# A change to a kernel

A Trainium2 kernel in Tile. Each change is traced through the code before it is run; then its result is given, and at the end why.

## The inputs

From the reference program:

~~~python
D_MODEL = 2048
BATCH = 1
SEQ = 256
DEPTH = 1
MEM_LEN = 256
N_BRANCH = 4
MIX_WIDTH = D_MODEL // 4
NSA_HEAD_DIM = 64
NSA_HEADS = MIX_WIDTH // NSA_HEAD_DIM
NSA_KV_GROUPS = 2
NSA_GQA = NSA_HEADS // NSA_KV_GROUPS
NSA_N_BRANCH = 3
NSA_CMP_LEN = 32
NSA_CMP_STRIDE = 16
NSA_SEL_BLOCK = 64
NSA_N_SEL = 16
NSA_WINDOW = 512
NSA_Q_BLOCK = 128
NSA_FORCE_SCORE = 1e6
HGRN_HEAD_DIM = 128
HGRN_HEADS = MIX_WIDTH // HGRN_HEAD_DIM
HGRN_CHUNK = 64
HGRN_F_MIN = 1e-6
POOL_WINDOWS = (2, 4, 8, 16)
POOL_GROUPS = 4
POOL_GROUP_DIM = MIX_WIDTH // POOL_GROUPS
SG_CHUNK = 128
SG_HEADS = 4
SG_HEAD_DIM = MIX_WIDTH // SG_HEADS
X_HEADS = 4
X_HEAD_DIM = 128
X_WIDTH = X_HEADS * X_HEAD_DIM
D_FF = 5632
CONV_WIDTH = 3
LN_EPS = 1e-5
NEG_INF = -1e30
DEEPNORM_ALPHA = (2 * DEPTH) ** 0.25
DEEPNORM_BETA = (8 * DEPTH) ** -0.25
W_IN_COLS = sum(IN_SPLITS)
kernel_name = 'hybrid_nsa_hgrn2_pool_sgu_deepnorm'
~~~

The reference program's inputs, by name, type and shape:

~~~text
x: float32 [1, 256, 2048]
mem: float32 [1, 256, 2048]
w_in: float32 [1, 2048, 13080]
nsa_cmp_pos: float32 [1, 2, 32, 64]
nsa_cmp_w: float32 [1, 2, 32, 64, 64]
hgrn_lb_logits: float32 [1, 512]
hgrn_norm_g: float32 [1, 512]
pool_w: float32 [1, 4, 128, 128]
pool_scale: float32 [1, 512]
sg_ln_g: float32 [1, 512]
sg_ln_b: float32 [1, 512]
sg_w: float32 [1, 4, 128, 128]
sg_b: float32 [1, 4, 128]
w_branch: float32 [1, 4, 512, 2048]
w_mix_out: float32 [1, 2048, 2048]
ln_mix_g: float32 [1, 2048]
ln_mix_b: float32 [1, 2048]
mem_ln_g: float32 [2048]
mem_ln_b: float32 [2048]
xattn_q: float32 [1, 2048, 512]
xattn_k: float32 [1, 2048, 512]
xattn_v: float32 [1, 2048, 512]
xattn_o: float32 [1, 512, 2048]
ln_x_g: float32 [1, 2048]
ln_x_b: float32 [1, 2048]
ffn_in: float32 [1, 2048, 11264]
ffn_conv_w: float32 [1, 3, 5632]
ffn_conv_b: float32 [1, 5632]
ffn_out: float32 [1, 5632, 2048]
ln_ffn_g: float32 [1, 2048]
ln_ffn_b: float32 [1, 2048]
~~~

## The kernel

This version passes the check below. Parts that the changes do not touch are left out, as marked.

~~~python
from contextlib import ExitStack
import numpy as np
import concourse.bass as bass
import concourse.tile as tile
from concourse import mybir
from concourse._compat import with_exitstack
F32 = mybir.dt.float32
F32R = mybir.dt.float32r
AF = mybir.ActivationFunctionType
ALU = mybir.AluOpType
AX = mybir.AxisListType
P = 128
T = 256
D = 2048
FF = 5632
EPS = 1e-5
ALPHA = 2.0 ** 0.25
NEG = -1e32
C_ID = 0
C_D0 = 128
C_D1 = 256
C_DC = 512
C_RM = 544
C_EPS = 545
C_MEMG = 546
C_MEMB = 562
C_MIXG = 578
C_MIXB = 594
C_LXG = 610
C_LXB = 626
C_PSC = 642
C_CW = 646
C_CB = 778
C_POS = 822
C_SEL = 886
C_END = 1014
LEVELS = (64, 32, 16, 8, 4, 2, 1)
CH_F, CH_Q, CH_I, CH_G = "hf", "hq", "hi", "hg"
@with_exitstack
def trunk_kernel(ctx: ExitStack, tc: tile.TileContext, A, out: bass.AP):
    nc = tc.nc
    ctx.enter_context(tc.manual_schedule())
    p_raw = ctx.enter_context(tc.tile_pool(name="raw", bufs=3))
    p_wh = ctx.enter_context(tc.tile_pool(name="wh", bufs=4))
    p_wl = ctx.enter_context(tc.tile_pool(name="wl", bufs=4))
    p_g = ctx.enter_context(tc.tile_pool(name="g", bufs=32))
    p_h = ctx.enter_context(tc.tile_pool(name="h", bufs=8))
    p_c = ctx.enter_context(tc.tile_pool(name="c", bufs=1))
    p_s = ctx.enter_context(tc.tile_pool(name="s", bufs=8))
    p_mm = ctx.enter_context(tc.tile_pool(name="mm", bufs=4, space=bass.MemoryType.PSUM))
    p_sd = ctx.enter_context(tc.tile_pool(name="sd", bufs=4, space=bass.MemoryType.PSUM))
    uid = [0]
    def nm(s):
        uid[0] += 1
        return f"{s}_{uid[0]}"
    def g_tile(shape, dt=F32, s="g"):
        return p_g.tile(shape, dt, tag="g", name=nm(s))
    def h_tile(shape, dt=F32, s="h"):
        return p_h.tile(shape, dt, tag="h", name=nm(s))
    def s_tile(n, s="s"):
        return p_s.tile([P, n], F32, tag=f"s{n}", name=nm(s))
    def mm_ps(s="mm"):
        return p_mm.tile([P, 512], F32, tag="mm", name=nm(s))
    def sd_ps(s="sd"):
        return p_sd.tile([P, 512], F32, tag="sd", name=nm(s))
    def rf(ap):
        return ap.bitcast(F32)
    V, S, G, PE = nc.vector, nc.scalar, nc.gpsimd, nc.tensor
    def split(h_out, l_out, src):
        S.copy(h_out, src)
        V.tensor_sub(l_out, src, rf(h_out))
    units = A["units"]
# ... lines 73 to 76 left out
    XT = []
    def issue_x(k0, n):
        r = xraw[k0 // 4]
        nc.sync.dma_start(r[:, k0 % 4:k0 % 4 + n, :], A["xT"][:, k0:k0 + n, :])
    def issue_dma():
        u = st["dma"]
        if u >= len(units):
            return
        src, n = units[u]
        if u < 4:
            xraw.append(g_tile([P, 4, T], s="xtraw"))
        r = p_raw.tile([P, 4, n], F32, tag="raw", name=nm("raw"))
        rr = r.rearrange("p a n -> p (a n)")
        if u == 0:
            issue_x(0, 1)
            for q in range(4):
                nc.sync.dma_start(rr[:, q * n:(q + 1) * n], src[:, q * n:(q + 1) * n])
                if q < 3:
                    issue_x(q + 1, 1)
        else:
            if u < 4:
                issue_x(4 * u, 4)
            nc.sync.dma_start(rr, src)
        raws[u] = r
        st["dma"] += 1
    def prep_one():
        i = st["prep"]
        u, hh = divmod(i, 2)
        if u >= len(units):
            return
        while st["dma"] <= u:
            issue_dma()
        n = units[u][1]
        r = raws[u]
        wh = p_wh.tile([P, 2, n], F32R, tag="wh", name=nm("wh"))
        wl = p_wl.tile([P, 2, n], F32R, tag="wl", name=nm("wl"))
        if i < 8:
            x2 = g_tile([P, 2, 2, T], F32R, s="xT")
            XT.append(x2)
            step_ = 1 if i < 2 else 2
            for q in range(0, 2, step_):
                split(x2[:, q:q + step_, 0, :], x2[:, q:q + step_, 1, :], xraw[u][:, 2 * hh + q:2 * hh + q + step_, :])
                split(wh[:, q:q + step_, :], wl[:, q:q + step_, :], r[:, 2 * hh + q:2 * hh + q + step_, :])
        else:
            split(wh, wl, r[:, 2 * hh:2 * hh + 2, :])
        preps[i] = (wh, wl)
        st["prep"] += 1
        if hh == 1:
            del raws[u]
            issue_dma()
    cur = [0]
    def next_half(ahead=2):
        i = cur[0]
        cur[0] += 1
        prep_to(i + ahead)
        return preps.pop(i)
    def prep_to(i):
        while st["prep"] <= min(i, 2 * len(units) - 1):
            prep_one()
    active = []
    def step():
        for gen in list(active):
            try:
                next(gen)
            except StopIteration:
                active.remove(gen)
    def drain():
        while active:
            step()
    def tm_half(ps, X, hb, nk, w, t):
        wh, wl = w
        n = wh.shape[2]
        for j in range(2):
            first = hb == 0 and j == 0
            last = hb == nk // 2 - 1 and j == 1
            xh = X[hb][:, j, 0, t * P:(t + 1) * P]
            xl = X[hb][:, j, 1, t * P:(t + 1) * P]
            PE.matmul(ps[:, :n], xh, wh[:, j, :], start=first, stop=False)
            PE.matmul(ps[:, :n], xh, wl[:, j, :], start=False, stop=False)
            PE.matmul(ps[:, :n], xl, wh[:, j, :], start=False, stop=last)
    def skewed(parts, evac):
        base = cur[0]
        ws = [next_half(min(2, len(parts) - 1 - k)) for k in range(len(parts))]
        for t in range(2):
            for k, (ps, X, hb, nk, ev) in enumerate(parts):
                tm_half(ps[t], X, hb, nk, ws[k], t)
                if ev is not None:
                    evac(ps[t], ev, t)
                if t == 1:
                    prep_to(base + len(parts) + k)
                step()
    def chunk_tm(X, nk, evac):
        ps = [mm_ps(), mm_ps()]
        for hb in range(nk // 2):
            w = next_half()
            for t in range(2):
                tm_half(ps[t], X, hb, nk, w, t)
            if hb == nk // 2 - 1:
                evac(ps)
            step()
    def chunk_fm(X, nk, evac, alloc=None):
        ps = [(alloc or mm_ps)() for _ in range(4)]
        for hb in range(nk // 2):
            wh, wl = next_half()
            for c in range(4):
                for j in range(2):
                    first = hb == 0 and j == 0
                    last = hb == nk // 2 - 1 and j == 1
                    x2 = X[hb][:, j, :, :].rearrange("p a t -> p (a t)")
                    if first:
                        PE.matmul(ps[c], wh[:, j, c * P:(c + 1) * P], x2, start=True, stop=False)
                    PE.matmul(ps[c][:, :T], wl[:, j, c * P:(c + 1) * P], X[hb][:, j, 0, :], start=False, stop=False)
                    if not first:
                        PE.matmul(ps[c], wh[:, j, c * P:(c + 1) * P], x2, start=False, stop=last)
            if hb == nk // 2 - 1:
                evac(ps)
            step()
    def fm_sum(dst, ps, scale=1.0, shape=None):
        tmp = h_tile([P, T], s="fmt")
        S.activation(tmp, ps[:, T:], AF.Copy, scale=scale)
        src, t2 = ps[:, :T], tmp[:, :]
        if shape is not None:
            src, t2 = shape(src), shape(t2)
        V.scalar_tensor_tensor(dst, src, scale, t2, op0=ALU.mult, op1=ALU.add)
    cst = p_c.tile([P, C_END], F32, tag="cst", name="cst")
    ident = cst[:, C_ID:C_ID + P]
    eps = cst[:, C_EPS:C_EPS + 1]
    def consts():
        yield
        yield
        G.dma_start(cst, A["cst"])
    def load(name, shape, s, pool=g_tile):
        t_ = pool(shape, s=s)
        G.dma_start(t_, A[name])
        return t_
    def load_row(name, n, s, pool=h_tile):
        t_ = pool([P, n], s=s)
        G.dma_start(t_, A[name].partition_broadcast(P))
        return t_
    BR = {}
    def br_alloc(n):
        BR[n] = [g_tile([P, 2, 2, T], F32R, s=f"br{n}") for _ in range(2)]
    done = set()
    hg = {}
    def hg_f(ps):
        fs = g_tile([P, 2, 512], s="hgf")
        for t in range(2):
            S.activation(fs[:, t, :], ps[t], AF.Sigmoid)
        hg["f"] = fs
    def hg_q(ps):
        hg["qk"] = [g_tile([P, 4, 2, P], s="qk") for _ in range(2)]
        for h in range(4):
            tmp = h_tile([P, T], s="fmt")
            S.copy(tmp, ps[h][:, T:])
            for t in range(2):
                V.tensor_add(hg["qk"][t][:, h, 1, :], ps[h][:, t * P:(t + 1) * P], tmp[:, t * P:(t + 1) * P])
        hg["q_ok"] = True
    def hg_i(ps):
        iv = g_tile([P, 2, 512], s="hgi")
        for t in range(2):
            S.copy(iv[:, t, :], ps[t])
        hg["i"] = iv
    def hg_g(ps):
        sg = g_tile([P, 2, 512], s="hgs")
        ng = load_row("norm_g", 512, "ng")
        for t in range(2):
            S.activation(sg[:, t, :], ps[t], AF.Silu)
            V.tensor_mul(sg[:, t, :], sg[:, t, :], ng)
        hg["sg"] = sg
    def hgrn():
        for _ in range(4):
            yield
        lg = load_row("lb_logits", 512, "lg")
        lbt = h_tile([P, 512], s="lb")
        oml = h_tile([P, 512], s="oml")
        hgm_raw = g_tile([P, 1024], s="hgmr")
        G.dma_start(hgm_raw, A["hgM"][:, 0:1024])
        hgm_raw2 = h_tile([P, 512], s="hgmr2")
        G.dma_start(hgm_raw2, A["hgM"][:, 640:1152])
        yield
        V.tensor_sub(lbt, lg, lg)
        S.activation(lbt, lbt, AF.Exp)
        V.reciprocal(oml, lbt)
        V.tensor_mul(lbt, lbt, oml)
        V.tensor_sub(lbt, lbt, lbt)
        V.tensor_scalar(oml, lbt, -1.0, 1.0, op0=ALU.mult, op1=ALU.add)
        hgm = g_tile([P, 1024], F32R, s="hgm")
        G.tensor_copy(hgm, hgm_raw)
        hgm2 = h_tile([P, 512], F32R, s="hgm2")
        G.tensor_copy(hgm2, hgm_raw2)
        hmask = load("hgmask", [P, 8, P], "hmask")
        yield
        while "f" not in hg:
            yield
        fs = hg["f"]
        lf = g_tile([P, 2, 512], s="lf")
        for t in range(2):
            f = fs[:, t, :]
            V.tensor_mul(f, f, oml)
            V.tensor_add(f, f, lbt)
            V.tensor_scalar(f, f, 1e-6, None, op0=ALU.max)
            S.activation(lf[:, t, :], f, AF.Ln)
            V.tensor_scalar(f, f, -1.0, 1.0, op0=ALU.mult, op1=ALU.add)
        yield
        lh = g_tile([P, 2, 512], F32R, s="lh")
        ll = g_tile([P, 2, 512], F32R, s="ll")
        for t in range(2):
            split(lh[:, t, :], ll[:, t, :], lf[:, t, :])
        while "q_ok" not in hg:
            yield
        qk = hg["qk"]
        for t in range(2):
            pt = sd_ps()
            for h in range(4):
                PE.transpose(pt[:, h * P:(h + 1) * P], fs[:, t, h * P:(h + 1) * P], ident)
            S.copy(qk[t][:, :, 0, :], pt.rearrange("p (h t) -> p h t", h=4))
            yield
        at = {}
        xs = {}
        def stage_a(h, t):
            x = g_tile([P, 8, P], s="X")
            for q in range(2):
                pe = sd_ps()
                for k, w in enumerate((lh, ll)):
                    c0 = t * P + q * 512
                    lhsT = w[:, t, h * P:(h + 1) * P]
                    rhs = hgm[:, c0:c0 + 512] if c0 + 512 <= 1024 else hgm2
                    PE.matmul(pe, lhsT, rhs, start=k == 0, stop=k == 1)
                S.activation(x[:, 4 * q:4 * q + 4, :], pe.rearrange("p (l t) -> p l t", l=4), AF.Exp)
            b = qk[t][:, h, :, :]
            ci, l0 = (0, 1) if t == 0 else (7, 0)
            V.tensor_mul(x[:, ci, :], x[:, ci, :], b[:, t, :])
            for n, m in enumerate(LEVELS):
                v = bass.AP(tensor=b.tensor, offset=b.offset, ap=[list(b.ap[0]), [2 * m, P // (2 * m)], [P + m, 2], [1, m]])
                xv = x[:, l0 + n, :].rearrange("p (b two m) -> p b two m", two=2, m=m)
                V.tensor_tensor(xv, xv, v, op=ALU.mult)
            xs[h, t] = (x, ci, l0)
        def stage_b(h, t):
            x, ci, l0 = xs[h, t]
            pm = g_tile([P, 8, P], s="Pm")
            for q in range(2):
                pp = sd_ps()
                for r in range(4):
                    n = 4 * q + r
                    o = pp[:, r * P:(r + 1) * P]
                    if n < 7:
                        PE.matmul(o, x[:, l0 + n, :], x[:, l0 + n, :], start=True, stop=True)
                    else:
                        PE.matmul(o, qk[t][:, h, 0, :], qk[t][:, h, 1, :], start=True, stop=True)
                V.tensor_mul(pm[:, 4 * q:4 * q + 4, :], pp.rearrange("p (l t) -> p l t", l=4), hmask[:, 4 * q:4 * q + 4, :])
            a = h_tile([P, 3, P], s="At") if t == 0 else at[h]
            at[h] = a
            V.tensor_reduce(out=a[:, t, :], in_=pm.rearrange("p l t -> p t l"), axis=AX.X, op=ALU.add)
            if t == 1:
                x0, c0, _ = xs[h, 0]
                pc = sd_ps()
                PE.matmul(pc[:, :P], x0[:, c0, :], x[:, ci, :], start=True, stop=True)
                S.copy(a[:, 2, :], pc[:, :P])
                del xs[h, 0], xs[h, 1]
        ot = [None, None]
        while "i" not in hg or "sg" not in hg:
            yield
        iv, sg = hg["i"], hg["sg"]
        on = g_tile([P, 2, 512], s="hgo")
        hss = s_tile(8, "hss")
        def stage_c(h):
            a = at[h]
            po = sd_ps()
            hs = slice(h * P, (h + 1) * P)
            PE.matmul(po[:, :P], a[:, 0, :], iv[:, 0, hs], start=True, stop=True)
            PE.matmul(po[:, P:2 * P], a[:, 2, :], iv[:, 0, hs], start=True, stop=False)
            PE.matmul(po[:, P:2 * P], a[:, 1, :], iv[:, 1, hs], start=False, stop=True)
            S.copy(on[:, :, hs], po[:, :2 * P].rearrange("p (t c) -> p t c", t=2))
            sq = h_tile([P, 2, P], s="sq")
            for t in range(2):
                S.activation(sq[:, t, :], on[:, t, hs], AF.Square, accum_out=hss[:, 2 * h + t:2 * h + t + 1])
# ... lines 353 to 362 left out
        hr = s_tile(8, "hr")
        V.tensor_scalar(hr, hss, 1.0 / P, EPS, op0=ALU.mult, op1=ALU.add)
        S.activation(hr, hr, AF.Sqrt)
        V.reciprocal(hr, hr)
        for t in range(2):
            for h in range(4):
                hs = slice(h * P, (h + 1) * P)
                V.scalar_tensor_tensor(on[:, t, hs], on[:, t, hs], hr[:, 2 * h + t:2 * h + t + 1], sg[:, t, hs], op0=ALU.mult, op1=ALU.mult)
        yield
        for t in range(2):
            pt = sd_ps()
            for h in range(4):
                PE.transpose(pt[:, h * P:(h + 1) * P], on[:, t, h * P:(h + 1) * P], ident)
            for q in range(2):
                o = BR[1][q]
                split(o[:, :, 0, t * P:(t + 1) * P], o[:, :, 1, t * P:(t + 1) * P],
                      pt[:, q * 256:(q + 1) * 256].rearrange("p (j t) -> p j t", j=2))
            yield
        done.add(1)
    ns = {}
    def ns_kv(ps):
# ... lines 384 to 388 left out
        for b in range(2):
            tmp = h_tile([P, T], s="fmt")
            S.copy(tmp, ps[2 + b][:, T:])
            for g in range(2):
                r = slice(64 * g, 64 * g + 64)
                V.tensor_add(kb[r, b, g, :], ps[2 + b][r, :T], tmp[r, :])
        ns["kc"], ns["vc"] = kc, vc
    def ns_q(ps):
        qt = g_tile([P, 4, T], s="nq")
        for j in range(4):
            fm_sum(qt[:, j, :], ps[j], scale=0.125)
        ns["q"] = qt
    def ns_v(ps):
        vp = ns["vp"]
        gs = s_tile(48, "gs")
        for t in range(2):
            pv = ps[t][:, :T].rearrange("p (b g e) -> p b g e", b=2, g=2)
            for g in range(2):
                S.copy(vp[:, t, :, g, 64 * g:64 * g + 64], pv[:, :, g, :])
            S.activation(gs[:, 24 * t:24 * t + 24], ps[t][:, T:T + 24], AF.Sigmoid)
        gv = gs[:, 0:24].rearrange("p (j n g) -> p j n g", j=4, n=3)[:, :, 0, :]
        V.tensor_scalar(gv, gv, cst[:, C_RM:C_RM + 1], None, op0=ALU.mult)
        ns["gs"] = gs
    def nsa_pre():
        ns["kb"] = g_tile([P, 2, 2, T], s="kb")
        G.memset(ns["kb"], 0.0)
        yield
        ns["vp"] = g_tile([P, 2, 2, 2, P], s="vp")
        G.memset(ns["vp"], 0.0)
        ns["kcb"] = p_c.tile([P, 2, 16], F32, tag="kcb", name="kcb")
        G.memset(ns["kcb"], 0.0)
        yield
# ... lines 421 to 506 left out
            sp = g_tile([P, 4, n], s="S")
# ... lines 508 to 531 left out
        def stage_t(j, t):
            sp = pr.pop((j, t))
            pt_s = g_tile([P, t + 1, 4, P], s="PT")
            for k in range(t + 1):
                pt = sd_ps()
                for n_ in range(4):
                    PE.transpose(pt[:, n_ * P:(n_ + 1) * P], sp[:, n_, k * P:(k + 1) * P], ident)
                if k == 0:
                    S.copy(pt_s[:, k, :, :], pt.rearrange("p (n t) -> p n t", n=4))
                else:
                    V.tensor_copy(pt_s[:, k, :, :], pt.rearrange("p (n t) -> p n t", n=4))
            pts[j, t] = pt_s
# ... lines 544 to 568 left out
    def pl_c(ps):
        c = g_tile([P, 2, 512], s="plc")
        for t in range(2):
            S.copy(c[:, t, :], ps[t])
        pl["c"] = c
# ... lines 574 to 603 left out
    def sg_v(ps):
        v = g_tile([P, 2, 512], s="sgv")
        for t in range(2):
            S.activation(v[:, t, :], ps[t], AF.Gelu_apprx_tanh)
        sgs["v"] = v
    def sg_u(ps):
        u = g_tile([P, 4, T], s="sgu")
        for c in range(4):
            fm_sum(u[:, c, :], ps[c])
        S.activation(u, u, AF.Gelu_apprx_tanh)
        sgs["u"] = u
    def sgu():
        while "v" not in sgs or 0 not in done:
            yield
        lng = load_row("sg_ln_g", 512, "slg")
        lnb = load_row("sg_ln_b", 512, "slb")
        wm = load("sg_wT", [P, 4, P], "wm", pool=h_tile)
        G.affine_select(out=wm, in_=wm, pattern=[[0, 4], [1, P]], compare_op=ALU.is_ge, fill=0.0, base=0, channel_multiplier=-1)
        v = sgs["v"]
        yield
        for t in range(2):
            stt = s_tile(6, "st6")
            V.bn_stats(stt, v[:, t, :])
            mv = s_tile(2, "mv")
            V.bn_aggr(mv, stt)
            rs = s_tile(1, "rs")
            S.activation(rs, mv[:, 1:2], AF.Sqrt, bias=eps)
            V.reciprocal(rs, rs)
            V.tensor_scalar(v[:, t, :], v[:, t, :], mv[:, 0:1], rs, op0=ALU.subtract, op1=ALU.mult)
            V.tensor_mul(v[:, t, :], v[:, t, :], lng)
            V.tensor_add(v[:, t, :], v[:, t, :], lnb)
            yield
        sb = h_tile([P, 4, P], s="sb")
        G.dma_start(sb, A["sg_b"].partition_broadcast(P))
        while "u" not in sgs:
            yield
        u = sgs["u"]
        br_alloc(3)
        yield
        for t in range(2):
            pv = sd_ps()
            for g in range(4):
                PE.matmul(pv[:, g * P:(g + 1) * P], v[:, t, g * P:(g + 1) * P], wm[:, g, :], start=True, stop=True)
# ... lines 647 to 649 left out
            for q in range(2):
                o = BR[3][q]
                split(o[:, :, 0, t * P:(t + 1) * P], o[:, :, 1, t * P:(t + 1) * P], tmp[:, 2 * q:2 * q + 2, :])
            yield
        done.add(3)
    active.append(consts())
    active.append(hgrn())
    chunk_tm(XT, 16, hg_f)
    chunk_fm(XT, 16, hg_q)
    chunk_tm(XT, 16, hg_i)
    active.append(nsa_pre())
    chunk_tm(XT, 16, hg_g)
    chunk_fm(XT, 16, ns_kv)
    active.append(nsa())
    chunk_tm(XT, 16, ns_v)
    chunk_fm(XT, 16, ns_q)
    chunk_tm(XT, 16, sg_v)
    active.append(sgu())
    chunk_fm(XT, 16, sg_u)
    active.append(pool_mix())
    chunk_tm(XT, 16, pl_c)
    MT = []
    def to_fm(tm, dst):
        for t in range(2):
            pt = sd_ps()
            for k in range(4):
                PE.transpose(pt[:, k * P:(k + 1) * P], tm[:, t, k * P:(k + 1) * P], ident)
            for q in range(2):
                o = dst[q]
                split(o[:, :, 0, t * P:(t + 1) * P], o[:, :, 1, t * P:(t + 1) * P],
                      pt[:, q * 256:(q + 1) * 256].rearrange("p (j t) -> p j t", j=2))
            yield
    def merge(dc, m, k, n):
        sig = g_tile([P, 2, 512], s="sig")
        def ev_gate(ps):
            for t in range(2):
                S.activation(sig[:, t, :], ps[t], AF.Sigmoid)
        def ev_y(ps):
            for t in range(2):
                if k == 0:
                    V.tensor_mul(m[:, t, :], ps[t], sig[:, t, :])
                else:
                    V.tensor_mul(sig[:, t, :], ps[t], sig[:, t, :])
                    V.tensor_add(m[:, t, :], m[:, t, :], sig[:, t, :])
        chunk_tm(XT, 16, ev_gate)
        while n not in done:
            step()
        chunk_tm(BR[n], 4, ev_y)
    for dc in range(4):
        m = g_tile([P, 2, 512], s="m")
        for k, n in enumerate((1, 0, 2, 3)):
            merge(dc, m, k, n)
        dst = [g_tile([P, 2, 2, T], F32R, s="mT") for _ in range(2)]
        MT += dst
        active.append(to_fm(m, dst))
    drain()
    def ln_stats(stt, t):
        mv = s_tile(2, "mv")
        V.bn_aggr(mv, stt[:, t, :, :].rearrange("p a b -> p (a b)"))
        rs = s_tile(1, "rs")
        S.activation(rs, mv[:, 1:2], AF.Sqrt, bias=eps)
        V.reciprocal(rs, rs)
        nmr = s_tile(1, "nmr")
        V.tensor_scalar(nmr, mv[:, 0:1], rs, -1.0, op0=ALU.mult, op1=ALU.mult)
        return rs, nmr
    def fm_ln(z, stt, cg, cb, dst):
        for t in range(2):
            rs, nmr = ln_stats(stt, t)
            S.activation(z[0][:, t, :], z[0][:, t, :], AF.Identity, bias=nmr, scale=rs)
            yield
            for n in range(4):
                if n < 3:
                    S.activation(z[n + 1][:, t, :], z[n + 1][:, t, :], AF.Identity, bias=nmr, scale=rs)
                pt = sd_ps()
                for k in range(4):
                    PE.transpose(pt[:, k * P:(k + 1) * P], z[n][:, t, k * P:(k + 1) * P], ident)
                full = h_tile([P, 4, P], s="lnf")
                for k in range(4):
                    c = 4 * n + k
                    V.tensor_scalar(full[:, k, :], pt[:, k * P:(k + 1) * P], cst[:, cg + c:cg + c + 1], cst[:, cb + c:cb + c + 1],
                                    op0=ALU.mult, op1=ALU.add)
                yield
                for q in range(2):
                    o = dst[2 * n + q]
                    split(o[:, :, 0, t * P:(t + 1) * P], o[:, :, 1, t * P:(t + 1) * P], full[:, 2 * q:2 * q + 2, :])
                yield
    def tm_ln(z, stt, t, gain, dst):
        gg, bb = gain
        rs, nmr = ln_stats(stt, t)
        def norm(n):
            h, r = divmod(n, 2)
            zz = z[n][:, t, :]
            S.activation(zz, zz, AF.Identity, bias=nmr, scale=rs)
            V.tensor_mul(zz, zz, gg[h][:, 512 * r:512 * r + 512])
            G.tensor_add(zz, zz, bb[h][:, 512 * r:512 * r + 512])
        norm(0)
        yield
        for n in range(4):
            if n < 3:
                norm(n + 1)
            pt = sd_ps()
            for k in range(4):
                PE.transpose(pt[:, k * P:(k + 1) * P], z[n][:, t, k * P:(k + 1) * P], ident)
            for q in range(2):
                o = dst[2 * n + q]
                split(o[:, :, 0, t * P:(t + 1) * P], o[:, :, 1, t * P:(t + 1) * P],
                      pt[:, q * 256:(q + 1) * 256].rearrange("p (j t) -> p j t", j=2))
            yield
    def load_gain(i):
        res = []
        for k in range(2):
            row = []
            for h in range(2):
                t_ = g_tile([P, 1024], s="gain")
                G.dma_start(t_, A["lnv"][2 * i + k, 1024 * h:1024 * h + 1024].partition_broadcast(P))
                row.append(t_)
            res.append(row)
        return res
    def new_x(k, s):
        return [g_tile([P, 2, 2, T], F32R, s=s) for _ in range(k)]
    MEMT = []
    def mem_gen():
        mt = []
        stt = s_tile(48, "stt")
        stv = stt.rearrange("p (t n s) -> p t n s", t=2, n=4)
        for n in range(4):
            t_ = g_tile([P, 2, 512], s="mem")
            G.dma_start(t_, A["memr"][n])
            mt.append(t_)
        yield
        yield
        for n in range(4):
            for t in range(2):
                V.bn_stats(stv[:, t, n, :], mt[n][:, t, :])
            yield
        MEMT.extend(new_x(8, "memT"))
        yield from fm_ln(mt, stv, C_MEMG, C_MEMB, MEMT)
    def residual(z, stv, done_t):
        def ev(ps, n, t):
            V.scalar_tensor_tensor(z[n][:, t, :], z[n][:, t, :], ALPHA, ps, op0=ALU.mult, op1=ALU.add)
            V.bn_stats(stv[:, t, n, :], z[n][:, t, :])
            if n == 3:
                done_t(t)
        return ev
    def residual_chunks(X, nk, z, stv, done_t):
        ev = residual(z, stv, done_t)
        nh = nk // 2
        todo = [(n, hb) for n in range(4) for hb in range(nh)]
        banks = {}
        for n, hb in todo[:-4]:
            if hb == 0:
                banks[n] = [mm_ps(), mm_ps()]
            w = next_half()
            for t in range(2):
                tm_half(banks[n][t], X, hb, nk, w, t)
            if hb == nh - 1:
                for t in range(2):
                    ev(banks[n][t], n, t)
            step()
        for n, hb in todo[-4:]:
            if n not in banks:
                banks[n] = [mm_ps(), mm_ps()]
        skewed([(banks[n], X, hb, nk, n if hb == nh - 1 else None) for n, hb in todo[-4:]], ev)
    def new_stats():
        stt = s_tile(48, "stt")
        return stt.rearrange("p (t n s) -> p t n s", t=2, n=4)
    z = []
    for n in range(4):
        t_ = g_tile([P, 2, 512], s="xr")
        G.dma_start(t_, A["xr"][n])
        z.append(t_)
    active.append(mem_gen())
    gain1 = load_gain(0)
    stv = new_stats()
    X1 = []
    def ln1(t):
        if t == 0:
            X1.extend(new_x(8, "x1T"))
        active.append(tm_ln(z, stv, t, gain1, X1))
    residual_chunks(MT, 16, z, stv, ln1)
    kt = g_tile([P, 4, T], s="kT")
    qx = g_tile([P, 4, T], s="qxT")
    def ev_to(dst):
        def ev(ps):
            for h in range(4):
                fm_sum(dst[:, h, :], ps[h])
        return ev
    chunk_fm(MEMT, 16, ev_to(kt))
    drain()
    chunk_fm(X1, 16, ev_to(qx))
    va = {}
    OX = new_x(2, "oxT")
    xscale = 128.0 ** -0.5
    def xattn():
        pps = []
        for t in range(2):
# ... lines 846 to 848 left out
            for q in range(2):
                sp = sd_ps()
                for r in range(2):
                    h = 2 * q + r
                    PE.matmul(sp[:, r * T:(r + 1) * T], qx[:, h, t * P:(t + 1) * P], kt[:, h, :], start=True, stop=True)
                V.tensor_reduce(out=mx[:, 2 * q:2 * q + 2], in_=sp.rearrange("p (r m) -> p r m", r=2), axis=AX.X, op=ALU.max)
                V.tensor_scalar(mx[:, 2 * q:2 * q + 2], mx[:, 2 * q:2 * q + 2], -xscale, None, op0=ALU.mult)
                for r in range(2):
                    h = 2 * q + r
                    S.activation(pr[:, h, :], sp[:, r * T:(r + 1) * T], AF.Exp, bias=mx[:, h:h + 1], scale=xscale, accum_out=sm[:, h:h + 1])
            V.reciprocal(sm, sm)
            for h in range(4):
                V.tensor_scalar(pr[:, h, :], pr[:, h, :], sm[:, h:h + 1], None, op0=ALU.mult)
            pps.append(pr)
            yield
        pvs = []
        for t in range(2):
            pr = pps[t]
            pt_s = g_tile([P, 2, 4, P], s="xPT")
            for k in range(2):
                pt = sd_ps()
                for h in range(4):
                    PE.transpose(pt[:, h * P:(h + 1) * P], pr[:, h, k * P:(k + 1) * P], ident)
                S.copy(pt_s[:, k, :, :], pt.rearrange("p (h t) -> p h t", h=4))
            pvs.append(pt_s)
            yield
        while "v" not in va:
            yield
        vx = va["v"]
        for t in range(2):
            po = sd_ps()
            for h in range(4):
                for k in range(2):
                    PE.matmul(po[:, h * P:(h + 1) * P], vx[:, k, h * P:(h + 1) * P], pvs[t][:, k, h, :], start=k == 0, stop=k == 1)
            for q in range(2):
                o = OX[q]
                split(o[:, :, 0, t * P:(t + 1) * P], o[:, :, 1, t * P:(t + 1) * P],
                      po[:, q * 256:(q + 1) * 256].rearrange("p (j t) -> p j t", j=2))
            yield
    def ev_v(ps):
        vx = g_tile([P, 2, 512], s="vx")
        for t in range(2):
            S.copy(vx[:, t, :], ps[t])
        va["v"] = vx
    active.append(xattn())
    chunk_tm(MEMT, 16, ev_v)
    gain2 = load_gain(1)
    stv2 = new_stats()
    drain()
    X2 = []
    def ln2(t):
        if t == 0:
            X2.extend(new_x(8, "x2T"))
        active.append(tm_ln(z, stv2, t, gain2, X2))
    residual_chunks(OX, 4, z, stv2, ln2)
    drain()
    for n in range(4):
        nc.sync.dma_start(A["x2"][n], z[n])
    UT = new_x(22, "uT")
    def ffn_gate(ps, c, gall):
        for k in range(4):
            f = 4 * c + k
            gt = h_tile([P, T + 2], s="gt")
            G.memset(gt[:, 0:2], 0.0)
            fm_sum(gt[:, 2:], ps[k])
            yield
            ac = h_tile([P, T], s="ac")
            cw = C_CW + 3 * f
            V.tensor_scalar(ac, gt[:, 0:T], cst[:, cw:cw + 1], cst[:, C_CB + f:C_CB + f + 1], op0=ALU.mult, op1=ALU.add)
            V.scalar_tensor_tensor(ac, gt[:, 1:T + 1], cst[:, cw + 1:cw + 2], ac, op0=ALU.mult, op1=ALU.add)
            V.scalar_tensor_tensor(ac, gt[:, 2:T + 2], cst[:, cw + 2:cw + 3], ac, op0=ALU.mult, op1=ALU.add)
            S.activation(gall[:, k, :], ac, AF.Silu)
            yield
    def ffn_up(ps, c, gall):
        for k in range(4):
            f = 4 * c + k
            u = h_tile([P, T], s="uf")
            fm_sum(u, ps[k])
            yield
            V.tensor_mul(u, u, gall[:, k, :])
            o = UT[f // 2]
            split(o[:, f % 2, 0, :], o[:, f % 2, 1, :], u)
            yield
    def ffn(c):
        gall = g_tile([P, 4, T], s="gall")
        chunk_fm(X2, 16, lambda ps: active.append(ffn_gate(ps, c, gall)))
        chunk_fm(X2, 16, lambda ps: active.append(ffn_up(ps, c, gall)), alloc=sd_ps)
    for c in range(11):
        ffn(c)
    drain()
    z = []
    for n in range(4):
        t_ = g_tile([P, 2, 512], s="xr2")
        G.dma_start(t_, A["x2"][n])
        z.append(t_)
    gain3 = load_gain(2)
    stv3 = new_stats()
    def ln3(t):
        def go():
            yield
            rs, nmr = ln_stats(stv3, t)
            for n in range(4):
                h, r = divmod(n, 2)
                zz = z[n][:, t, :]
                gg, bb = (gain3[k][h][:, 512 * r:512 * r + 512] for k in range(2))
                S.activation(zz, zz, AF.Identity, bias=nmr, scale=rs)
                V.tensor_mul(zz, zz, gg)
                (G if n % 2 else V).tensor_add(zz, zz, bb)
                nc.sync.dma_start(out[t * P:(t + 1) * P, n * 512:(n + 1) * 512], zz)
                yield
        active.append(go())
    residual_chunks(UT, 44, z, stv3, ln3)
    drain()
def _shape_constants():
    p = np.arange(P)
    s = np.arange(T)
    c = np.zeros((P, C_MEMG), np.float32)
    c[:, C_ID:C_ID + P] = np.eye(P)
    d0 = p[:, None] - s[None, :P]
    c[:, C_D0:C_D0 + P] = np.where(d0 >= 0, -d0, NEG)
    d1 = P + p[:, None] - s[None, :]
    c[:, C_D1:C_D1 + T] = np.where(d1 >= 0, -d1, NEG)
    for t in range(2):
        dc = P * t + p[:, None] - (16 * np.arange(15)[None, :] + 31)
        c[:, C_DC + 16 * t:C_DC + 16 * t + 15] = np.where(dc >= 0, -dc, NEG)
        c[:, C_DC + 16 * t + 15] = NEG
    c[:, C_RM] = p >= 31
    c[:, C_EPS] = EPS
    hm = np.zeros((P, 9, P), np.float32)
    u, t = p[:, None], p[None, :]
    hm[:, 0] = u > t
    hm[:, 8] = u <= t
# ... lines 981 to 989 left out
    for g, w in enumerate((2, 4, 8, 16)):
        src, dst = full[:, None], full[None, :]
        cnt = np.minimum(dst + 1, w).astype(np.float32)
        b = np.where((src <= dst) & (src > dst - w), np.float32(1.0) / cnt, 0.0).astype(np.float32)
        b = b - (src == dst)
        band[:, g, :T] = b[:P, :]
        band[:, g, T:] = b[P:, P:]
    vm = np.zeros((P, 4, P), np.float32)
    for j in range(4):
        for g in range(2):
            r = j * 32 + g * 16
            vm[r:r + 15, j, g * 64:g * 64 + 64] = 1.0
    return c, hm.reshape(P, 1152), mask, band, vm
def _units(w, cols):
    k = w.shape[0]
    return np.ascontiguousarray(w[:, cols].reshape(k // 512, 4, P, -1).transpose(0, 2, 1, 3))
def _layout(i):
    L = {}
# ... lines 1008 to 1011 left out
    b0, c0, d0, m0 = 1304, 3352, 3864, 4888
    def blk(o):
        return np.arange(o, o + 512)
    seq = []
    for cols in (blk(b0 + 512), blk(b0), blk(b0 + 1024), blk(b0 + 1536), np.concatenate([kv[0], kv[1], kv[2], kv[4]])):
        seq.append(_units(w_in, cols))
    L["wv"] = _units(w_in, np.concatenate([kv[3], kv[5], gcols])).reshape(4, P, -1)
    for cols in (qcols, blk(d0 + 512), blk(d0), blk(c0)):
        seq.append(_units(w_in, cols))
    wb = i["w_branch"][0]
    arows = np.arange(512).reshape(2, 4, 64).transpose(1, 0, 2).reshape(-1)
    for dc in range(4):
        for n in (1, 0, 2, 3):
            seq.append(_units(w_in, blk(m0 + n * D + dc * 512)))
            w = wb[n][arows] if n == 0 else wb[n]
            seq.append(_units(w, blk(dc * 512)))
    for n in range(4):
        seq.append(_units(i["w_mix_out"][0], blk(n * 512)))
    seq.append(_units(i["xattn_k"][0], blk(0)))
    seq.append(_units(i["xattn_q"][0], blk(0)))
    seq.append(_units(i["xattn_v"][0], blk(0)))
    for n in range(4):
        seq.append(_units(i["xattn_o"][0], blk(n * 512)))
    fi = i["ffn_in"][0]
    for c in range(11):
        seq.append(_units(fi, blk(c * 512)))
        seq.append(_units(fi, blk(FF + c * 512)))
    for n in range(4):
        seq.append(_units(i["ffn_out"][0], blk(n * 512)))
    L["wa"] = np.concatenate(seq, 0).reshape(-1, P, 2048)
    L["xT"] = np.ascontiguousarray(i["x"][0].T.reshape(16, P, T).transpose(1, 0, 2))
    L["xr"] = np.ascontiguousarray(i["x"][0].reshape(2, P, 4, 512).transpose(2, 1, 0, 3))
    L["memr"] = np.ascontiguousarray(i["mem"][0].reshape(2, P, 4, 512).transpose(2, 1, 0, 3))
    cst, hm, mask, band, vm = _shape_constants()
    sel = np.zeros((P, P), np.float32)
    sel[:16] = np.tile(np.eye(16, dtype=np.float32), 8)
    def pv(a):
        return a.reshape(-1, P).T
    cw = i["ffn_conv_w"][0].reshape(3, 44, P).transpose(2, 1, 0).reshape(P, 132)
    pos = i["nsa_cmp_pos"][0]
    pos = np.concatenate([pos, pos], 2).transpose(2, 0, 1).reshape(P, 64)
    L["cst"] = np.ascontiguousarray(np.concatenate([
# ... lines 1054 to 1068 left out
    L["lnv"] = np.stack([i["ln_mix_g"][0], i["ln_mix_b"][0], i["ln_x_g"][0], i["ln_x_b"][0], i["ln_ffn_g"][0], i["ln_ffn_b"][0]])
    return {k: np.ascontiguousarray(v) for k, v in L.items()}
def _unit_list(A):
    u = [(A["wa"][k], 512) for k in range(A["wa"].shape[0])]
    return u[:20] + [(A["wv"][k], 280) for k in range(4)] + u[20:]
def kernel(**inputs):
    import concourse.bacc as _bacc
    import concourse.tile as _tile
    from concourse.bass_utils import run_bass_kernel_spmd as _run
    nc = _bacc.Bacc("TRN2", target_bir_lowering=False, num_devices=1)
    lay = _layout({k: np.asarray(v) for k, v in inputs.items()})
    arrays, A = {}, {}
    for name, a in lay.items():
        arrays[f"in_{name}"] = a
        A[name] = nc.dram_tensor(f"in_{name}", a.shape, mybir.dt.from_np(a.dtype), kind="ExternalInput").ap()
    A["units"] = _unit_list(A)
    A["x2"] = nc.dram_tensor("x2_scratch", (4, P, 2, 512), F32, kind="Internal").ap()
    out = nc.dram_tensor("out_0", (T, D), F32, kind="ExternalOutput").ap()
    with _tile.TileContext(nc) as tc:
        trunk_kernel(tc, A, out)
    r = _run(nc, [arrays], core_ids=[0])
    return r.results[0]["out_0"].reshape(1, T, D)
~~~

## The check

Each version is built for the chip and then run in the instruction-level simulator with its race detector on. The run must end, and the outputs must be finite and agree with the reference within bounds. A version can fail by a data race, a semaphore race, a deadlock, NaN or inf, wrong values, a read of memory that it has not written, or a refusal by the build. The simulator fills memory that was never written with NaN and refuses most reads of bytes that still belong to an earlier tile. Tile gives a tile its slot at its first write; tiles of one tag take their slots in the order in which the code first writes them, while other ready work may be reordered; a deadlock over slots is found when the kernel is built. The race detector takes semaphore waits and drains, with what follows from them, as order. Queue order serves between TensorE's matmuls and transposes, except in the row-tile case below; on another engine it does not order a compute instruction's write after an earlier compute instruction's read, whatever the distance. It also counts as data races, when nothing orders them, two engines on one PSUM bank and 32-partition quadrant, reads included; two matmuls from different row tiles of one tiling mode into one bank and quadrant; and two Pool instructions in which different Q7 cores both read or both write the same 16 partitions, the cores being counted from each operand's start partition. A wait on an engine's compute instruction covers its earlier compute instructions. Most reads of SBUF or PSUM bytes last written under another tensor's name are refused, padding included.

## Change 1, to the kernel above

~~~diff
--- before.py
+++ after.py
@@ -99,6 +99,7 @@
             nc.sync.dma_start(rr, src)
         raws[u] = r
         st["dma"] += 1
+    spill = set()
     def prep_one():
         i = st["prep"]
         u, hh = divmod(i, 2)
@@ -108,8 +109,11 @@
             issue_dma()
         n = units[u][1]
         r = raws[u]
-        wh = p_wh.tile([P, 2, n], F32R, tag="wh", name=nm("wh"))
-        wl = p_wl.tile([P, 2, n], F32R, tag="wl", name=nm("wl"))
+        if i in spill:
+            wh, wl = g_tile([P, 2, n], F32R, s="wh"), g_tile([P, 2, n], F32R, s="wl")
+        else:
+            wh = p_wh.tile([P, 2, n], F32R, tag="wh", name=nm("wh"))
+            wl = p_wl.tile([P, 2, n], F32R, tag="wl", name=nm("wl"))
         if i < 8:
             x2 = g_tile([P, 2, 2, T], F32R, s="xT")
             XT.append(x2)
@@ -154,15 +158,17 @@
             PE.matmul(ps[:, :n], xh, wh[:, j, :], start=first, stop=False)
             PE.matmul(ps[:, :n], xh, wl[:, j, :], start=False, stop=False)
             PE.matmul(ps[:, :n], xl, wh[:, j, :], start=False, stop=last)
-    def skewed(parts, evac):
+    def skewed(parts, evac, ahead=0):
         base = cur[0]
-        ws = [next_half(min(2, len(parts) - 1 - k)) for k in range(len(parts))]
+        ws = []
         for t in range(2):
             for k, (ps, X, hb, nk, ev) in enumerate(parts):
+                if t == 0:
+                    ws.append(next_half(min(2, len(parts) - 1 - k) if not ahead else ahead))
                 tm_half(ps[t], X, hb, nk, ws[k], t)
                 if ev is not None:
                     evac(ps[t], ev, t)
-                if t == 1:
+                if t == 1 and not ahead:
                     prep_to(base + len(parts) + k)
                 step()
     def chunk_tm(X, nk, evac):
@@ -256,7 +262,9 @@
         yield
         V.tensor_sub(lbt, lg, lg)
         S.activation(lbt, lbt, AF.Exp)
+        yield
         V.reciprocal(oml, lbt)
+        yield
         V.tensor_mul(lbt, lbt, oml)
         V.tensor_sub(lbt, lbt, lbt)
         V.tensor_scalar(oml, lbt, -1.0, 1.0, op0=ALU.mult, op1=ALU.add)
@@ -277,11 +285,12 @@
             V.tensor_scalar(f, f, 1e-6, None, op0=ALU.max)
             S.activation(lf[:, t, :], f, AF.Ln)
             V.tensor_scalar(f, f, -1.0, 1.0, op0=ALU.mult, op1=ALU.add)
-        yield
+            yield
         lh = g_tile([P, 2, 512], F32R, s="lh")
         ll = g_tile([P, 2, 512], F32R, s="ll")
         for t in range(2):
             split(lh[:, t, :], ll[:, t, :], lf[:, t, :])
+            yield
         while "q_ok" not in hg:
             yield
         qk = hg["qk"]
@@ -711,10 +720,10 @@
         V.reciprocal(rs, rs)
         nmr = s_tile(1, "nmr")
         V.tensor_scalar(nmr, mv[:, 0:1], rs, -1.0, op0=ALU.mult, op1=ALU.mult)
-        return rs, nmr
+        return rs, nmr, mv
     def fm_ln(z, stt, cg, cb, dst):
         for t in range(2):
-            rs, nmr = ln_stats(stt, t)
+            rs, nmr, _ = ln_stats(stt, t)
             S.activation(z[0][:, t, :], z[0][:, t, :], AF.Identity, bias=nmr, scale=rs)
             yield
             for n in range(4):
@@ -733,9 +742,9 @@
                     o = dst[2 * n + q]
                     split(o[:, :, 0, t * P:(t + 1) * P], o[:, :, 1, t * P:(t + 1) * P], full[:, 2 * q:2 * q + 2, :])
                 yield
-    def tm_ln(z, stt, t, gain, dst):
+    def tm_ln(z, stt, t, gain, dst, wait):
         gg, bb = gain
-        rs, nmr = ln_stats(stt, t)
+        rs, nmr, _ = ln_stats(stt, t)
         def norm(n):
             h, r = divmod(n, 2)
             zz = z[n][:, t, :]
@@ -743,7 +752,8 @@
             V.tensor_mul(zz, zz, gg[h][:, 512 * r:512 * r + 512])
             G.tensor_add(zz, zz, bb[h][:, 512 * r:512 * r + 512])
         norm(0)
-        yield
+        for _ in range(wait):
+            yield
         for n in range(4):
             if n < 3:
                 norm(n + 1)
@@ -791,7 +801,7 @@
             if n == 3:
                 done_t(t)
         return ev
-    def residual_chunks(X, nk, z, stv, done_t):
+    def residual_chunks(X, nk, z, stv, done_t, ahead=0):
         ev = residual(z, stv, done_t)
         nh = nk // 2
         todo = [(n, hb) for n in range(4) for hb in range(nh)]
@@ -809,7 +819,7 @@
         for n, hb in todo[-4:]:
             if n not in banks:
                 banks[n] = [mm_ps(), mm_ps()]
-        skewed([(banks[n], X, hb, nk, n if hb == nh - 1 else None) for n, hb in todo[-4:]], ev)
+        skewed([(banks[n], X, hb, nk, n if hb == nh - 1 else None) for n, hb in todo[-4:]], ev, ahead)
     def new_stats():
         stt = s_tile(48, "stt")
         return stt.rearrange("p (t n s) -> p t n s", t=2, n=4)
@@ -825,7 +835,7 @@
     def ln1(t):
         if t == 0:
             X1.extend(new_x(8, "x1T"))
-        active.append(tm_ln(z, stv, t, gain1, X1))
+        active.append(tm_ln(z, stv, t, gain1, X1, (5, 5)[t]))
     residual_chunks(MT, 16, z, stv, ln1)
     kt = g_tile([P, 4, T], s="kT")
     qx = g_tile([P, 4, T], s="qxT")
@@ -899,12 +909,11 @@
     def ln2(t):
         if t == 0:
             X2.extend(new_x(8, "x2T"))
-        active.append(tm_ln(z, stv2, t, gain2, X2))
-    residual_chunks(OX, 4, z, stv2, ln2)
-    drain()
-    for n in range(4):
-        nc.sync.dma_start(A["x2"][n], z[n])
-    UT = new_x(22, "uT")
+        active.append(tm_ln(z, stv2, t, gain2, X2, (4, 4)[t]))
+    first = cur[0] + 4
+    spill.update(range(first, first + 4))
+    residual_chunks(OX, 4, z, stv2, ln2, ahead=4)
+    UT = {}
     def ffn_gate(ps, c, gall):
         for k in range(4):
             f = 4 * c + k
@@ -926,14 +935,55 @@
             fm_sum(u, ps[k])
             yield
             V.tensor_mul(u, u, gall[:, k, :])
-            o = UT[f // 2]
+            o = ut(f)
             split(o[:, f % 2, 0, :], o[:, f % 2, 1, :], u)
             yield
+    def ut(f):
+        if f // 2 not in UT:
+            UT[f // 2] = g_tile([P, 2, 2, T], F32R, s="uT")
+        return UT[f // 2]
     def ffn(c):
         gall = g_tile([P, 4, T], s="gall")
         chunk_fm(X2, 16, lambda ps: active.append(ffn_gate(ps, c, gall)))
         chunk_fm(X2, 16, lambda ps: active.append(ffn_up(ps, c, gall)), alloc=sd_ps)
-    for c in range(11):
+    def up_first(up, gall):
+        ps = [mm_ps(), mm_ps()]
+        skewed([(ps, X2, hb, 16, None) for hb in range(4)], None)
+        for hb in range(4, 8):
+            w = next_half()
+            for t in range(2):
+                tm_half(ps[t], X2, hb, 16, w, t)
+                if hb == 7:
+                    S.copy(up[:, t, :], ps[t])
+            step()
+        def rest():
+            yield
+            for k in range(4):
+                pt = sd_ps()
+                for t in range(2):
+                    PE.transpose(pt[:, t * P:(t + 1) * P], up[:, t, k * P:(k + 1) * P], ident)
+                S.copy(upT[:, k, :], pt[:, :T])
+                yield
+            while not fin:
+                yield
+            for k in range(4):
+                V.tensor_mul(upT[:, k, :], upT[:, k, :], gall[:, k, :])
+                o = ut(k)
+                split(o[:, k % 2, 0, :], o[:, k % 2, 1, :], upT[:, k, :])
+                yield
+        fin = []
+        upT = g_tile([P, 4, T], s="upT")
+        active.append(rest())
+        def gate0(ps):
+            def go():
+                yield from ffn_gate(ps, 0, gall)
+                fin.append(1)
+            active.append(go())
+        chunk_fm(X2, 16, gate0)
+    up_first(g_tile([P, 2, 512], s="up0"), g_tile([P, 4, T], s="gall"))
+    for n in range(4):
+        nc.sync.dma_start(A["x2"][n], z[n])
+    for c in range(1, 11):
         ffn(c)
     drain()
     z = []
@@ -945,17 +995,21 @@
     stv3 = new_stats()
     def ln3(t):
         def go():
-            yield
-            rs, nmr = ln_stats(stv3, t)
+            rs, nmr, mv = ln_stats(stv3, t)
             for n in range(4):
                 h, r = divmod(n, 2)
                 zz = z[n][:, t, :]
                 gg, bb = (gain3[k][h][:, 512 * r:512 * r + 512] for k in range(2))
-                S.activation(zz, zz, AF.Identity, bias=nmr, scale=rs)
-                V.tensor_mul(zz, zz, gg)
-                (G if n % 2 else V).tensor_add(zz, zz, bb)
-                nc.sync.dma_start(out[t * P:(t + 1) * P, n * 512:(n + 1) * 512], zz)
-                yield
+                if n % 2:
+                    S.activation(zz, zz, AF.Identity, bias=nmr, scale=rs)
+                    G.tensor_mul(zz, zz, gg)
+                    G.tensor_add(zz, zz, bb)
+                else:
+                    V.scalar_tensor_tensor(zz, zz, mv[:, 0:1], gg, op0=ALU.subtract, op1=ALU.mult)
+                    V.scalar_tensor_tensor(zz, zz, rs, bb, op0=ALU.mult, op1=ALU.add)
+                (S if n % 2 else nc.sync).dma_start(out[t * P:(t + 1) * P, n * 512:(n + 1) * 512], zz)
+                if t == 0:
+                    yield
         active.append(go())
     residual_chunks(UT, 44, z, stv3, ln3)
     drain()
@@ -1034,8 +1088,8 @@
         seq.append(_units(i["xattn_o"][0], blk(n * 512)))
     fi = i["ffn_in"][0]
     for c in range(11):
-        seq.append(_units(fi, blk(c * 512)))
-        seq.append(_units(fi, blk(FF + c * 512)))
+        pair = [_units(fi, blk(c * 512)), _units(fi, blk(FF + c * 512))]
+        seq += pair if c else pair[::-1]
     for n in range(4):
         seq.append(_units(i["ffn_out"][0], blk(n * 512)))
     L["wa"] = np.concatenate(seq, 0).reshape(-1, P, 2048)
~~~

### Trace

1. Hunks in order.
- `spill` / `prep_one`: chosen halves take `wh`, `wl` from tag "g" (32 slots) instead of tags wh, wl (4 each).
- `skewed`: weights are fetched inside the t=0 loop; optional `ahead`.
- `hgrn`: extra yields.
- `ln_stats` also returns `mv`; `fm_ln` and `tm_ln` adapt, and `tm_ln` yields `wait` times.
- `residual_chunks` passes `ahead`; ln1 waits 5, ln2 waits 4.
- The drain after the attention residual goes, the x2 store moves, and `UT` becomes a lazy dict.
- `up_first`: up for c=0 runs token-major in two mm banks, then gate0 in four mm banks; `rest` transposes in sd banks.
- The loop starts at c=1.
- `ln3`: new arithmetic and queues.
- `_layout`: the c=0 pair is swapped.

2. Spill indices. Let c be `cur[0]` before the OX residual. Preps reach c+1 by then, so `first = c+4` is not yet prepared. nk=4 gives nh=2, eight halves c..c+7; `todo[-4:]` is c+4..c+7, all spilled. `next_half(4)` at c+4 prepares through c+8, and at c+7 through c+11. Halves c+8..c+11 take the wh slots of c..c+3, whose matmuls come before. No cycle arises here. The g slots: z 4, gain2 4, OX 2, spill 8, X2 8 make 26; up0, gall and upT make 29, within 32.

3. Is X2 written before `up_first` reads it? `ln2(0)` is appended at t=0, k=3. Number that step 1. Steps 1 to 4 spend the four yields; step 5, the last of the residual, writes X2[0], X2[1] for t=0. Steps 6, 7, 8 write pairs 2-3, 4-5, 6-7. The t=0 reads of X2[0..3] fall before steps 6, 7, 8, 9, so each finds its data. `ln2(1)` takes its first step at step 5 and writes X2[0], X2[1] at step 9 and X2[2], X2[3] at step 10. The t=1 reads start after step 9, and X2[2] is read after step 11. hb=4..7 begin after step 13, when all is written.

4. Is the x2 store recorded after z is final? `norm(3)` for t=1 is traced at step 11; `up_first` spans 20 steps, and the store stands after it. The DRAM read-back remains far later.

5. The skewed call in `up_first`: halves c+8..c+11 are already prepared. `prep_to(base + 4 + k)` stands after the t=1 matmuls of part k, so c+12 takes the slot that c+8 has given up. hb=4..7 then settle to preparation two ahead. This closes by the position of that line.

6. Values for c=0. `pair[::-1]` puts the up weights first, as `up_first` needs. The transposes of `up[:, t, k*P:...]` give features on partitions and tokens on the free axis, matching `gall[:, k, :]`. `fin` is set only after all four Silu writes are traced, so `rest` multiplies complete data. `ut(f)` fills keys 0..21, and `UT[hb]` is read after the drain.

7. Banks of `rest`: it spends one yield, then one sd bank per step in steps 2 to 5 of the gate0 chunk. Each bank is copied out in its own step. The sd banks are free well before c=1's up chunk.

8. Banks of gate0: `chunk_fm(X2, 16, gate0)` uses the default `mm_ps`, so all four mm slots. `evac` at hb=7 only appends a generator. The following `step()` runs `fm_sum` for k=0 alone. Then `up_first` returns, and `ffn(1)` calls `chunk_fm(X2, 16, ...)`, again with mm slots and no drain. Formerly gate in mm was always followed by up in sd, giving the generator eight steps. Can the new chunk obtain its banks?

9. Let h be c=1's first half. At hb=0 PE writes the new ps[0], whose old bank was read. The new ps[1] must wait for the old ps[1]. The generator's second step, after hb=0, is the convolution for k=0; the third, after hb=1, reads ps[1]; the fifth, after hb=3, reads ps[2]; the seventh, after hb=5, reads ps[3].

10. Does something on ScalarE stand before those reads? hb=0 prepares h+2 (slot of h-2), and hb=1 prepares h+3 (slot of h-1); both are free, so the read of ps[1] can go. hb=2 calls `next_half()`, preparing h+4: `S.copy(h_out, src)` writes the wh slot of h. That slot is released only after hb=0's matmuls on `wh[:, j, 2*P:...]` and `3*P`, which write the new ps[2] and ps[3]. Those wait for the old ps[2] and ps[3], whose `S.activation(tmp, ps[:, T:], ...)` stands behind that same copy on ScalarE. The cycle is PE on ps[2], ps[2] on ScalarE, ScalarE on wh(h), wh(h) on PE.

11. Can order rescue it? The kernel enters `tc.manual_schedule()`. With each engine kept in code order the cycle is closed. If later ready ScalarE work were moved ahead of the blocked copy, the activation for ps[2] could run. The printed lines do not settle this.

12. ln3: `(z - mean)*g`, then `*rs + b`, equals the former affine result. `mv` is written by `bn_aggr` under its own name. All GpSimd operands are in SBUF, on equal partitions, and the DMA on the ScalarE queue is a plain copy. With the yield only for t=0, all four slices of t=1 are traced at once, after its last `bn_stats`.

13. The hgrn yields: `oml` is read by the mul after the reciprocal, `lf` is complete before the splits, and `lh`, `ll` before `stage_a`. `while n not in done: step()` absorbs the delay. Parts of hgrn, nsa and pool_mix are left out, so their exact slot pressure is not counted. ln1's wait of 5 is covered by the drain before X1 is read.

14. Weighing: the X2 timing, spill, x2 store, layout and final norm all close. What stays open is the two consecutive mm chunks with a deferred evacuation. In code order that makes a slot cycle at c=1, hb=2, to be found while building. The forecast is a deadlock, with doubt only over reordering on ScalarE.

Verdict before the run: it deadlocks (chance of passing: 36 in 100).

### Result

The version deadlocked.

~~~text
DeadlockException: Deadlock detected!
Tile wh_1373_7845 (needed by I-7847, InstTensorCopy from kernel.py::70) is waiting for a slot of tag 'wh' of pool 'wh' (bufs=4); all of that tag's slots are held by wh_1353_7737, wh_1355_7757, wh_1365_7793, wh_1368_7818.
Tile mm_1363_7791 (needed by I-7805, InstMatmult from kernel.py::193) is waiting for a slot of tag 'mm' of pool 'mm' (bufs=4); all of that tag's slots are held by mm_1332_7593, mm_1333_7594, mm_1361_7789, mm_1362_7790.
Tile raw_1394_7978 (needed by I-7979, InstDMACopy from kernel.py::99) is waiting for a slot of tag 'raw' of pool 'raw' (bufs=3); all of that tag's slots are held by raw_1370_7822, raw_1378_7874, raw_1386_7926.
If the tiles on a line above must be live at the same time, raise bufs= for their tag or give some of them another tag.
  line 1141, in kernel: with _tile.TileContext(nc) as tc:
~~~

## Trying a fix

Step 10 found this cycle. `wh_1373` is the copy's slot, held by `wh_1353`; `mm_1363` is the new `ps[2]`, while `mm_1332` and `mm_1333` are gate0's unread banks. Gate0 needs sd banks, as ordinary up chunks have, and `rest` must then transpose in mm.

~~~diff
--- before.py
+++ after.py
@@ -960,5 +960,5 @@
             yield
             for k in range(4):
-                pt = sd_ps()
+                pt = mm_ps()
                 for t in range(2):
                     PE.transpose(pt[:, t * P:(t + 1) * P], up[:, t, k * P:(k + 1) * P], ident)
@@ -980,5 +980,5 @@
                 fin.append(1)
             active.append(go())
-        chunk_fm(X2, 16, gate0)
+        chunk_fm(X2, 16, gate0, alloc=sd_ps)
     up_first(g_tile([P, 2, 512], s="up0"), g_tile([P, 4, T], s="gall"))
     for n in range(4):
~~~

Gate0 holds four sd banks, and its generator reads the last one at its seventh step, during c=1's mm gate chunk and before c=1's sd up chunk. `rest` takes four mm banks one at a time during gate0 and copies each out in its own step, so c=1 finds them free. The ln2 transposes have left sd before gate0 starts. No tile is added. The remaining risk is a later fault that the deadlock hid, in slot order or in ln3, and it looks small. Chance of passing: 87 in 100.

The patched version passed the check.

The run confirms that the two patched lines together cure the deadlock, and that no second fault in the check lay behind it; the patched version was not run on a chip. It does not show what either line does alone. The patch adds no wait of its own: it exchanges the pools of `gate0` and of the transposes in `rest`. Every part of the change stays.

## Why change 1 failed

Rule, from the message and code: under `tc.manual_schedule()`, the release of a slot must not be traced behind an instruction of the same engine that itself waits, directly or through other slots, for that release. Before the change each gate chunk in mm was followed by an up chunk in sd, so the deferred evacuation had eight more steps before mm was asked for again.

On a chip. The build stops while the instructions are being ordered, so no program exists and nothing reaches a chip.

The trace in hindsight. Step 8 raised the question of two mm chunks in a row, and steps 9 and 10 decided it; both hold. Step 11 left open whether later ScalarE work could pass the blocked copy; the result settles that here it did not. The trace did not foresee the raw line, which is a consequence. Step 13 left slot pressure in unprinted parts of hgrn, nsa and pool_mix uncounted; the patched version keeps those yields and passes. The trace's forecast named no second fault, and the patched version keeps the spill, the moved x2 store and the new `ln3`.

To carry over. When a chunk order or a drain is changed around deferred evacuations, list which pool each consecutive chunk takes and at which step each old bank is read. Then look for weight preparation traced earlier on the evacuating engine that itself waits for the blocked matmuls.
